# A change to a kernel

A Trainium2 kernel in raw Bass. Each change is traced through the code before it is run; then its result is given, and at the end why.

## The inputs

From the reference program:

~~~python
D_MODEL = 1024
BATCH = 1
SEQ = 256
DEPTH = 1
N_MEM = 256
D_LRU = D_MODEL // 2
LRU_BLOCKS = 8
LRU_BLOCK_DIM = D_LRU // LRU_BLOCKS
CONV_WIDTH = 4
LRU_C = 8.0
D_ATTN = D_MODEL - D_LRU
ATTN_HEADS = 8
ATTN_HEAD_DIM = D_ATTN // ATTN_HEADS
MOBA_BLOCK = 256
MOBA_TOPK = 3
MOBA_Q_CHUNK = 16
D_IN = 2 * D_LRU + 3 * D_ATTN
CROSS_HEADS = 4
CROSS_HEAD_DIM = D_MODEL // CROSS_HEADS
PEER_KEYS = 128
PEER_EXPERTS = PEER_KEYS * PEER_KEYS
PEER_HEADS = 8
PEER_TOPK = 16
PEER_QDIM = 256
PEER_HALF = PEER_QDIM // 2
PEER_TOKEN_CHUNK = 128
PEER_V_SCALE = 0.5
EPS = 1e-6
NEG = -1e30
kernel_name = "hymba_rglru_moba_peer_block"
_drawn_inputs = setup_inputs
def setup_inputs(seed: int = 0) -> dict:
    key = jax.random.key(seed)
    ks = jax.random.split(key, 32)
    def normal(k, shape, scale):
        return jax.random.normal(k, shape, jnp.float32) * scale
    def gain(k, shape):
        return 1.0 + normal(k, shape, 0.02)
    L = DEPTH
    u_a = jax.random.uniform(ks[8], (L, D_LRU), jnp.float32, minval=0.9, maxval=0.999)
    p_a = u_a ** (1.0 / LRU_C)
    lru_lambda = jnp.log(p_a) - jnp.log1p(-p_a)
    return {
        "x": normal(ks[0], (BATCH, SEQ, D_MODEL), 1.0),
        "mem": normal(ks[1], (BATCH, N_MEM, D_MODEL), 1.0),
        "ln_mix_g": gain(ks[2], (L, D_MODEL)),
        "w_in": normal(ks[3], (L, D_MODEL, D_IN), D_MODEL ** -0.5),
        "conv_w": normal(ks[4], (L, CONV_WIDTH, D_LRU), CONV_WIDTH ** -0.5),
        "conv_b": normal(ks[5], (L, D_LRU), 0.01),
        "lru_wa": normal(ks[6], (L, LRU_BLOCKS, LRU_BLOCK_DIM, LRU_BLOCK_DIM), LRU_BLOCK_DIM ** -0.5),
        "lru_ba": normal(ks[7], (L, D_LRU), 0.01),
        "lru_wx": normal(ks[9], (L, LRU_BLOCKS, LRU_BLOCK_DIM, LRU_BLOCK_DIM), LRU_BLOCK_DIM ** -0.5),
        "lru_bx": normal(ks[10], (L, D_LRU), 0.01),
        "lru_lambda": lru_lambda,
        "gn_lru_g": gain(ks[11], (L, D_LRU)),
        "gn_attn_g": gain(ks[12], (L, D_ATTN)),
        "w_out": normal(ks[13], (L, D_MODEL, D_MODEL), D_MODEL ** -0.5),
        "ln_cross_g": gain(ks[14], (L, D_MODEL)),
        "ln_mem_g": gain(ks[15], (L, D_MODEL)),
        "w_cq": normal(ks[16], (L, D_MODEL, D_MODEL), D_MODEL ** -0.5),
        "w_ck": normal(ks[17], (L, D_MODEL, D_MODEL), D_MODEL ** -0.5),
        "w_cv": normal(ks[18], (L, D_MODEL, D_MODEL), D_MODEL ** -0.5),
        "w_co": normal(ks[19], (L, D_MODEL, D_MODEL), D_MODEL ** -0.5),
        "ln_ffn_g": gain(ks[20], (L, D_MODEL)),
        "peer_wq": normal(ks[21], (L, D_MODEL, PEER_HEADS * PEER_QDIM), D_MODEL ** -0.5),
        "peer_subkeys": normal(ks[22], (L, PEER_HEADS, 2, PEER_KEYS, PEER_HALF), PEER_HALF ** -0.5),
        "peer_u": normal(ks[23], (L, PEER_EXPERTS, D_MODEL), D_MODEL ** -0.5),
        "peer_v": normal(ks[24], (L, PEER_EXPERTS, D_MODEL), PEER_V_SCALE),
        "ln_final_g": gain(ks[25], (D_MODEL,)),
    }
def setup_inputs(seed=0):
    import zlib
    import numpy as np
    out = dict(_drawn_inputs(seed))
    spreads = {}
    factors = {'lru_ba': 8.0,
     'lru_bx': 6.934,
     'gn_lru_g': 2.789,
     'ln_cross_g': 7.406,
     'ln_mem_g': 6.05,
     'ln_final_g': 7.841,
     'ln_ffn_g': 8.0}
    for name, (base, spread) in spreads.items():
        noise = np.random.default_rng([zlib.crc32(name.encode()), seed]).standard_normal(out[name].shape)
        drawn = base * np.exp(spread * noise) if base else spread * noise
        out[name] = __import__('jax').numpy.asarray(drawn.astype(out[name].dtype))
    for name, factor in factors.items():
        out[name] = (out[name] * factor).astype(out[name].dtype)
    return out
~~~

## The kernel

This version passes the check below. Parts that the changes do not touch are left out, as marked.

~~~python
from contextlib import ExitStack
import concourse.bass as bass
from concourse import mybir
F32 = mybir.dt.float32
F32R = mybir.dt.float32r
U32 = mybir.dt.uint32
ALU = mybir.AluOpType
ACT = mybir.ActivationFunctionType
X = mybir.AxisListType.X
XY = mybir.AxisListType.XY
ds = bass.ds
P = 128
T, D = 256, 1024
TT, DC = T // P, D // P
LC = 4
HEADS, DH = 8, 64
CHEADS, CDH = 4, 256
PH, TOPK, KEYS = 8, 16, 128
CONV = 4
EPS = 1e-6
NEG = -1e30
LOWEST = -3.0e38
# ... lines 23 to 29 stand in the diff
NPAR = _at
UNITS = ([("w_in", WCOL * i, "cols") for i in range(8)] + [("w_in", WCOL * i, "rows") for i in range(8, 10)]
         + [("w_ck", WCOL * i, "cols") for i in range(4)] + [("w_cv", WCOL * i, "rows") for i in range(3)]
# ... lines 33 to 37 left out
WRAW = 4
POOL_LOW = (U_CQ, U_PQ)
# ... lines 40 to 48 stand in the diff
SETS = ((0, 0, 64, 8), (0, 64, 64, 8), (1, 0, 32, 4), (1, 32, 32, 4))
BATCHES = ((0, 0, 1), (0, 1, 3), (0, 3, 5), (0, 5, PH), (1, 0, PH))
EARLY = 2
PARTS0 = 14
# ... lines 53 to 59 stand in the diff
        def at(name, off, shape, dt=F32):
            return nc.alloc_sbuf_tensor_at(name, [P] + shape, dt, offset=base + off)
# ... lines 62 to 94 stand in the diff
        eq = at("eq", m, [2, TOPK, TOPK])
        rwork = at("rwork", m + 2 * K, [P])
        topv = at("topv", m + 2 * K + 512, [3, TOPK])
        topi = at("topi", m + 2 * K + 704, [3, TOPK], U32)
        posu = at("posu", m + 2 * K + 896, [2, TOPK], U32)
        dest = at("dest", m + 3 * K + 512, [PH * TOPK])
# ... lines 101 to 103 left out
        tcol = at("tcol", m, [8]); m += 32
# ... lines 105 to 113 left out
        xs = at("xs", 88 * K, [TT, D])
# ... lines 115 to 129 left out
        bank = [ctx.enter_context(nc.psum_tensor(f"bank{i}", [P, 512], F32)) for i in range(4, 8)]
        acc = ctx.enter_context(nc.psum_tensor("acc", [P, 4, 512], F32))
        SS, RS = 0, 16
        ND = 32
        SP = 48
# ... lines 135 to 144 stand in the diff
        s_sq, s_var, s_std, s_t0, s_res, s_xs, s_tr, s_th, s_tl = (sem(n) for n in (
            "s_squares", "s_variance", "s_deviation", "s_tile0_mm", "s_residual", "s_scaled", "s_transposed", "s_t_high", "s_t_low"))
        s_rcp = sem("s_reciprocal")
        s_pool, s_dve = sem("s_pool_chain"), sem("s_dve_chain")
        s_spe, s_spc = sem("s_softplus_exp"), sem("s_softplus_done")
        s_cv, s_lg, s_sg, s_at, s_b2, s_sqr, s_y = (sem(n) for n in (
# ... lines 151 to 158 left out
        s_sca = [sem(f"s_scattered{i}") for i in range(len(SETS))]
        s_kt, s_kte = sem("s_key_cols_mm"), sem("s_key_cols")
        s_oi, s_ojq, s_oja, s_gm, s_gw, s_fx = (sem(n) for n in (
            "s_onehot_i", "s_sq_distance", "s_onehot_j", "s_route_mm", "s_route_placed", "s_late_gelu_used"))
        s_wb = [sem(f"s_wmap{i}") for i in range(2)]
# ... lines 164 to 172 stand in the diff
        def rows(ap):
            return ap.rearrange("(t p) d -> p t d", p=P)
        wd = {n: a.rearrange("(c p) n -> p c n", p=P) for n, a in w.items()}
        vd = v.rearrange("(i q j) d -> q i j d", i=KEYS, j=2)
# ... lines 177 to 199 left out
        def eslot(k, part, second):
            return (hl[:, 0], hl[:, 1], hl2, hl3v if second else hl3u)[k][:, part]
        wz = wmap.rearrange("(p a n) o -> p a (n o)", p=P, n=512)
        wm = wmap.rearrange("(i j t) o -> i j (t o)", i=KEYS, t=WT)
# ... lines 204 to 210 stand in the diff
        @block.sync
        def _(sp):
            for t in range(TT):
                sp.dma_start(xr[:, t], x[P * t:P * t + P, :]).then_inc(s_x[t], 16)
            sp.dma_start(pars[:], par).then_inc(s_par, 16)
            sp.dma_start(wraw[:, 0, 0:4], wd["w_in"][:, 0:4, 0:WCOL]).then_inc(s_w0, 16)
            sp.dma_start(wraw[:, 0, 4:8], wd["w_in"][:, 4:8, 0:WCOL]).then_inc(s_wr[0], 16)
            def unit(u):
# ... lines 219 to 221 left out
                sp.dma_start(wraw[:, u % WRAW], wd[name][:, :, c0:c0 + WCOL]).then_inc(s_wr[u % WRAW], 16)
            unit(1)
# ... lines 224 to 230 stand in the diff
                    sp.dma_start(bd[q, k, :, q], src[half::2].rearrange("m d e -> d m e")).then_inc(s_bd, 16)
            for u in range(WRAW, NU):
                unit(u)
                if u % 2 == 0 and u // 2 - U_CK // 2 in range(NZERO):
                    z = (u - U_CK) // 2
                    n = KEYS * WT // 512 // NZERO
                    sp.dma_start(wz[:, z * n:z * n + n], zeros[:].unsqueeze(1).broadcast_to([P, n, 512])).then_inc(s_zero, 16)
                if u == U_CO + 1:
                    sp.dma_start(keys[:], keys_t).then_inc(s_keys, 16)
# ... lines 240 to 273 stand in the diff
            nc.gpsimd.memset(zeros[:], 0.0).then_inc(s_const, 1)
            nc.gpsimd.memset(ident[:], 0.0).then_inc(s_pool, 1)
# ... lines 276 to 281 left out
            nc.gpsimd.affine_select(out=mask[:, P:3 * P], in_=mask[:, P:3 * P], compare_op=ALU.is_ge, fill=NEG, base=P,
                                    pattern=[[-1, 2 * P]], channel_multiplier=1).then_inc(s_const, 1)
            nc.gpsimd.iota(iota[:], pattern=[[1, P]], base=0, channel_multiplier=0,
                           allow_small_or_imprecise_dtypes=True).then_inc(s_const, 1)
            nc.gpsimd.memset(ones[:], 1.0).then_inc(s_const, 1)
# ... lines 287 to 292 stand in the diff
            pool.wait_ge(s_gss, 1)
            add(r_[:, 0], r_[:, 1]).then_inc(s_gad, 1)
            add(r_[:, 2], r_[:, 3]).then_inc(s_gad, 1)
            pool.wait_ge(s_gad, 2)
            add(r_[:, 0], r_[:, 2]).then_inc(s_gad, 1)
# ... lines 298 to 306 left out
            for b, (t, h0, h1) in enumerate(BATCHES):
                pool.wait_ge(s_gr, b + 1)
                for h in range(h0, h1):
                    for k in (2 * t, 2 * t + 1):
                        nr = SETS[k][3]
                        if h:
                            pool.wait_ge(s_sca[k], 16 * nr * h)
                        for r in range(nr):
                            nc.gpsimd.indirect_dma_start(
                                out=wmap, out_offset=bass.IndirectOffsetOnAxis(ap=set_ranks(widx, k)[:, h, r:r + 1], axis=0),
                                in_=set_ranks(gate, k)[:, h, r:r + 1], in_offset=None, compute_op=ALU.add).then_inc(s_sca[k], 16)
# ... lines 318 to 332 stand in the diff
                act.wait_ge(s_wr[u % WRAW], 16 * (u // WRAW + 1))
                if u >= 2:
                    act.wait_ge(s_wmm, u - 1)
                nc.scalar.activation(wsp[:, u % 2, 0], wraw[:, u % WRAW], ACT.Copy).then_inc(s_wh, 1)
# ... lines 337 to 341 left out
            def take_out(u):
                act.wait_ge(s_wmm, u + 1)
                dst = unit_dst(u)
# ... lines 345 to 353 left out
            def squares(n, t, src, junk):
                nc.scalar.activation(junk[:, t], src[:, t], ACT.Square,
                                     accum_out=stat[:, SS + 2 * n + t:SS + 2 * n + t + 1]).then_inc(s_sq, 1)
            def split0(c0, c1):
                return nc.scalar.activation(wsp[:, 0, 0, c0:c1], wraw[:, 0, c0:c1], ACT.Copy)
            def t_high(k, gain, dst):
                for c in range(DC):
                    if c % 2 == 0:
                        act.wait_ge(s_tr, 4 * k + c // 2 + 1)
                    nc.scalar.activation(dst[:, c, 0], bank[c // 2][:, T * (c % 2):T * (c % 2) + T], ACT.Copy,
                                         scale=pcol(gain, c)).then_inc(s_th, 1)
# ... lines 365 to 386 left out
            act.wait_ge(s_par, 16)
            t_high(0, "ln_mix", xt)
            w_high(1)
            act.wait_ge(s_mem, 16)
# ... lines 391 to 397 stand in the diff
            for mch in range(LC):
                nc.scalar.activation(cv_[:, mch], cx[:, mch, 0:T], ACT.Identity, scale=pcol("conv_w", mch),
                                     bias=pcol("conv_b", mch)).then_inc(s_cv, 1)
# ... lines 401 to 530 left out
            def split_high(k, landed, free, ready, second=False):
                if landed is not None:
                    act.wait_ge(s_raw[k], landed)
                if free is not None:
                    act.wait_ge(*free)
# ... lines 536 to 548 stand in the diff
                    act.wait_ge(s_gm, g - 1)
                for k in range(GRP):
                    last = nc.scalar.activation(oh_j[:, slot, k], iota[:], ACT.Square, scale=-1.0,
                                                bias=kt3[:, 1, t0 + k:t0 + k + 1])
# ... lines 553 to 555 left out
            for u in range(U_PQ, NU):
# ... lines 557 to 563 left out
                if u > U_PQ + 5:
# ... lines 565 to 575 stand in the diff
                landed = 16 * ((j + 4) // 4 + 1)
                if j < KEYS - 4:
# ... lines 578 to 580 left out
                if exps < len(BATCHES) and j == batch_key(exps) + 2:
                    gate_exp(exps)
# ... lines 583 to 613 stand in the diff
            chain = [0]
            def link(ins):
                chain[0] += 1
                ins.then_inc(s_dve, 1)
                dve.wait_ge(s_dve, chain[0])
# ... lines 619 to 664 left out
                    V.scalar_tensor_tensor(cv_[:, mch], cx[:, mch, s:s + T], pcol("conv_w", LC * s + mch), cv_[:, mch],
                                           ALU.mult, ALU.add).then_inc(s_cv, 1)
# ... lines 667 to 812 left out
            def split_low(k, ready, have, second=False):
                dve.wait_ge(*have)
                V.tensor_tensor(eslot(k, 1, second), raw[:, k // 2, k % 2], eslot(k, 0, second).bitcast(F32),
                                ALU.subtract).then_inc(ready, 1)
# ... lines 817 to 829 left out
            def route_part(n, part):
# ... lines 831 to 840 left out
                else:
                    V.tensor_scalar(posu[:, 0], topi[:, 2], 4, None, ALU.logical_shift_right)
                    link(V.tensor_scalar(posu[:, 1], topi[:, 2], 15, None, ALU.bitwise_and))
                    link(V.tensor_tensor(eq[:].rearrange("p a k b -> p (a k) b"),
                                         flat(posu[:]).unsqueeze(2).broadcast_to([P, 2 * TOPK, TOPK]),
                                         iota[:, 0:TOPK].unsqueeze(1).broadcast_to([P, 2 * TOPK, TOPK]), ALU.is_equal))
                    link(V.tensor_tensor(eq[:], eq[:], topi[:, 0:2].unsqueeze(2).broadcast_to([P, 2, TOPK, TOPK]), ALU.mult))
# ... lines 848 to 857 stand in the diff
                to = dest[:, ks].rearrange("p (h k) -> p h k", k=TOPK)
                gs = stat[:, GS:GS + n]
# ... lines 860 to 865 stand in the diff
                        p, src, rs = slice(nt * r, nt * r + nt), slice(t0, t0 + nt), slice(nr * r, nr * r + nr)
                        V.tensor_copy(set_ranks(gate, k)[p, h0:h1], ex[src, :, rs])
                        last = V.tensor_copy(set_ranks(widx, k)[p, h0:h1], to[src, :, rs])
                last.then_inc(s_gr, 1)
            def onehots_i(g):
                t0, slot = group_token(g) - HT, g % 2
# ... lines 872 to 878 left out
            def place(g):
                dve.wait_ge(s_gm, g + 1)
                j0, c = ROUTE0 + 2 * g, P + group_token(g)
                dve.wait_ge(s_ua, j0)
                w = bank[2 + g % 2][:].rearrange("p (t j) -> p j t", t=GRP)
                aw = act_w[:, :, c:c + GRP]
                V.tensor_copy(aw[:, j0:KEYS], w[:, j0:KEYS])
                V.tensor_tensor(aw[:, 0:j0], w[:, 0:j0], aw[:, 0:j0], ALU.mult).then_inc(s_gw, 1)
            def late_gelu(j):
# ... lines 888 to 897 stand in the diff
                    gates(0)
# ... lines 899 to 904 left out
            for k in (1, 2, 3):
                split_low(k, s_ul, (s_uh, k + 1))
# ... lines 907 to 916 stand in the diff
                    split_low_halves(j % 4, s_ul, (s_uh, j + 5))
                elif j < KEYS - 4:
# ... lines 919 to 931 left out
                if j == ROUTE0 - 2:
                    dve.wait_ge(s_kte, 1)
# ... lines 934 to 955 stand in the diff
                for t in range(TT):
# ... lines 957 to 962 left out
            def unit(u, xin, fresh=None, part=(0, DC)):
# ... lines 964 to 969 left out
                kind = UNITS[u][2]
                wh, wl = wsp[:, u % 2, 0], wsp[:, u % 2, 1]
                for k in range(2):
                    q = slice(P * k, P * k + P)
                    groups = ((0, LC), (LC, DC)) if kind == "groups" else ((0, DC),)
                    for g, (c0, c1) in enumerate(groups):
                        dst = acc[:, 2 * (u % 2) + k, WCOL * g:WCOL * g + WCOL]
# ... lines 977 to 1006 left out
            def head_pv(h):
# ... lines 1008 to 1010 left out
                    pe.wait_ge(s_pve, h)
# ... lines 1012 to 1018 stand in the diff
            transposes(1, mr)
            unit(2, xt)
            unit(3, xt)
            pe.wait_ge(s_bd, 64)
            pe.wait_ge(s_cv, CONV * LC)
# ... lines 1024 to 1115 left out
            def key_scores(h):
# ... lines 1117 to 1119 left out
                for t in range(TT):
                    for a in range(2):
                        c = T * t + KEYS * a
# ... lines 1123 to 1141 stand in the diff
                for c in range(DC):
                    pe.matmul(dst, uh[:, c], xt[:, c, 0], start=(c == 0), stop=False)
# ... lines 1144 to 1155 left out
            def route(g):
                slot = g % 2
# ... lines 1158 to 1164 left out
            for j in range(WEAVE, KEYS):
# ... lines 1166 to 1168 left out
                if j == WEAVE:
                    pe.wait_ge(s_gr, len(BATCHES))
                    pe.wait_ge(s_ua, WEAVE)
                    for k in range(3):
                        last = pe.transpose(bank[2][:, P * k:P * k + P], krow[:, 1, k], ident[:])
# ... lines 1174 to 1201 stand in the diff
    from concourse.bass_utils import run_bass_kernel_spmd as run
    def chunks(a, n):
        return np.asarray(a).reshape(-1, n, P).transpose(2, 0, 1).reshape(P, -1)
# ... lines 1205 to 1211 stand in the diff
    arrays = {
# ... lines 1213 to 1226 stand in the diff
~~~

## The check

Each version is built for the chip and then run in the instruction-level simulator with its race detector on. The run must end, and the outputs must be finite and agree with the reference within bounds. A version can fail by a data race, a semaphore race, a deadlock, NaN or inf, wrong values, a read of memory that it has not written, or a refusal by the build. The simulator fills memory that was never written with NaN and refuses most reads of bytes that still belong to an earlier tile.

## Change 1, to the kernel above

~~~diff
--- before.py
+++ after.py
@@ -23,7 +23,7 @@
 WCOL = 256
 PAR = {}
 _at = 0
-for _name, _n in (("ln_mix", DC), ("ln_mem", DC), ("ln_cross", DC), ("ln_ffn", DC), ("gn_lru", LC), ("gn_attn", LC),
+for _name, _n in (("ln_mix", DC), ("ln_mem", DC), ("ln_cross", DC), ("ln_ffn", DC), ("gn_lru", LC), ("gn_attn", LC), ("ln_final", DC),
                   ("conv_w", CONV * LC), ("conv_b", LC), ("ba", LC), ("bx", LC), ("lam", LC)):
     PAR[_name] = (_at, _n)
     _at += _n
@@ -40,9 +40,14 @@
 ACT_SCALED = ((2, 1), (3, 0))
 DVE_EVAC = set(range(U_OUT, U_CV3)) | set(range(U_CO, U_PQ))
 GRP = 4
-HT = P // 2
-NGRP = HT // GRP
+NS = 32
+DT = T - NS
+HT = P - 2 * NS
+OT = 32
+NGRP = OT // GRP
 WT = P + HT
+NSD = NS * PH * TOPK // P
+FMA0, NVG = 34, 3
 NZERO = 6
 WBK = 2
 NWB = KEYS // WBK
@@ -53,7 +58,7 @@
 HALVES = 72
 WEAVE = 92
 ROUTE0 = 95
-def build(nc, x, mem, par, wa, wx, w, keys_t, u_t, v, g_final, wmap, out):
+def build(nc, x, mem, par, wa, wx, w, keys_t, u_t, v, wmap, adump, xres, out):
     ctx = ExitStack()
     with ctx:
         base = 16512
@@ -62,33 +67,45 @@
         def sem(name):
             return ctx.enter_context(nc.semaphore(name))
         K = 1024
-        act_w = at("act_w", 0, [KEYS, T])
+        act_s = at("act_s", 0, [KEYS, NS])
+        act_w = at("act_w", 16 * K, [KEYS, DT])
+        vg = at("vg", 0, [NVG, D])
+        acc_s = at("acc_s", 12 * K, [D])
+        fin = at("fin", 16 * K, [DC, T])
+        ysq = at("ysq", 24 * K, [DC, T])
+        rst = at("rst", 32 * K, [T])
         xr = at("xr", 128 * K, [TT, D])
         xt = at("xt", 136 * K, [DC, 2, T], F32R)
         raw = at("raw", 152 * K, [2, 2, D])
         hl = at("hl", 168 * K, [2, 2, D], F32R)
         hl2 = at("hl2", 128 * K, [2, D], F32R)
         hl3v = at("hl3v", 136 * K, [2, D], F32R)
-        gfin = at("gfin", 146 * K, [D])
-        fin = at("fin", 96 * K, [TT, D])
+        xr2 = at("xr2", 144 * K, [TT, D])
         m = 184 * K
         ident = at("ident", m, [P]); m += 512
         iota = at("iota", m, [P]); m += 512
-        pars = at("pars", m, [NPAR]); m += 288
+        pars = at("pars", m, [NPAR]); m += 320
         ones = at("ones", m, [8]); m += 32
         stat = at("stat", m, [112]); m += 448
         oh_at = m
         hl3u = at("hl3u", m, [2, D], F32R)
+        whl2 = at("whl2", m, [4, 2, DT], F32R)
         m += 8 * K
-        whl = at("whl", m, [4, 2, T], F32R)
+        whl = at("whl", m, [4, 2, DT], F32R)
         mask = at("mask", m, [3 * P])
         krow = at("krow", m, [TT, 3, P])
         zeros = at("zeros", m + 4 * K, [512])
         oh_i = at("oh_i", m, [2, GRP, P])
         oh_j = at("oh_j", m + 4 * K, [2, GRP, P])
         m += 8 * K
-        kt3 = at("kt3", m, [3, HT])
-        late = at("late", m + 768, [2, HT])
+        kt3 = at("kt3", m, [3, OT])
+        gate_s = at("gate_s", m + 384, [NSD])
+        idx_v = at("idx_v", m + 512, [NSD], U32)
+        idx_a = at("idx_a", m + 640, [NSD], U32)
+        late = at("late", m + 768, [2, OT])
+        aw_s = at("aw_s", m + 1024, [NSD])
+        w_s = at("w_s", m + 1152, [NSD])
+        sel = at("sel", m + 4352, [NS])
         wblk = at("wblk", m + 1280, [2, WBK, WT])
         cand = at("cand", m, [256])
         candw = at("candw", m + K, [256])
@@ -135,10 +152,10 @@
         QS = 96
         WARM = 104
         GS = 72
-        s_par, s_mem, s_bd, s_keys, s_gf, s_out = (sem(n) for n in (
-            "s_par", "s_mem", "s_bd", "s_keys", "s_gf", "s_out"))
+        s_par, s_mem, s_bd, s_keys, s_xd, s_xr2, s_out = (sem(n) for n in (
+            "s_par", "s_mem", "s_bd", "s_keys", "s_residual_stored", "s_residual_back", "s_out"))
         s_x = [sem(f"s_x{i}") for i in range(TT)]
-        s_w0, s_w0h, s_w0l, s_warm, s_yt = (sem(n) for n in ("s_w0_first", "s_w0_first_high", "s_w0_first_low", "s_warm", "s_y_tile0"))
+        s_w0, s_w0h, s_w0l, s_warm, s_yc = (sem(n) for n in ("s_w0_first", "s_w0_first_high", "s_w0_first_low", "s_warm", "s_y_chunk"))
         s_wr = [sem(f"s_wraw{i}") for i in range(WRAW)]
         s_wh, s_wl, s_wlp, s_wmm, s_weva, s_wevd = (sem(n) for n in ("s_w_high", "s_w_low", "s_w_low_pool", "s_w_mm", "s_w_evac_act", "s_w_evac_dve"))
         s_const = sem("s_const")
@@ -164,9 +181,12 @@
         s_A = sem("s_weighed")
         s_raw = [sem(f"s_raw{i}") for i in range(4)]
         s_uh, s_ul, s_um, s_ua = (sem(n) for n in ("s_u_high", "s_u_low", "s_u_mm", "s_u_gelu"))
-        s_seed = sem("s_seed")
+        s_ad, s_ag, s_ws, s_fma, s_al = (sem(n) for n in (
+            "s_act_dumped", "s_act_gathered", "s_sparse_weights", "s_sparse_fma", "s_al_sums"))
+        s_vg = [sem(f"s_v_rows{i}") for i in range(NVG)]
+        s_one, s_ysp = sem("s_ones_square"), sem("s_y_sparse")
         s_vh, s_vl, s_Wh, s_Wl, s_vm = (sem(n) for n in ("s_v_high", "s_v_low", "s_a_high", "s_a_low", "s_v_mm"))
-        s_fs, s_fv, s_fd, s_fin = (sem(n) for n in ("s_fin_squares", "s_fin_var", "s_fin_dev", "s_fin"))
+        s_ya, s_fs, s_ss, s_fd, s_fin = (sem(n) for n in ("s_y_added", "s_fin_squares", "s_fin_sums", "s_fin_dev", "s_fin"))
         def pcol(name, c, n=1):
             o = PAR[name][0] + c
             return pars[:, o:o + n]
@@ -204,7 +224,14 @@
         def ubank(j):
             return bank[j % 4] if j < WEAVE else bank[j % 2]
         def group_token(g):
-            return P - GRP * (g + 1)
+            return HT + OT - GRP * (g + 1)
+        def wslots(p):
+            return (whl if p % 4 < 2 else whl2)[:, 2 * (p % 2):2 * (p % 2) + 2]
+        def fma_step(c):
+            return FMA0 + c * (KEYS - 4 - FMA0) // NSD
+        ones_sq = iota
+        def vbank(c):
+            return acc[:, c] if c < 4 else bank[c - 4]
         def placed(j):
             return GRP * max(0, min(NGRP, (j - ROUTE0) // 2 + 1))
         block = ctx.enter_context(nc.Block())
@@ -224,7 +251,7 @@
             sp.dma_start(mr[:], rows(mem)).then_inc(s_mem, 16)
             for u in range(2, WRAW):
                 unit(u)
-            sp.wait_ge(s_const, 10)
+            sp.wait_ge(s_const, 11)
             for k, src in enumerate((wa, wx)):
                 for half in range(2):
                     q = slice(64 * half, 64 * half + 64)
@@ -240,34 +267,43 @@
             sp.wait_ge(s_pv, 8 + 4)
             for k in range(4):
                 sp.dma_start(raw[:, k // 2, k % 2], u_t[k // 2][:, k % 2]).then_inc(s_raw[k], 16)
-            with sp.Fori(1, KEYS // 4) as it:
-                for k in range(4):
-                    sp.wait_ge(s_ul, it * 4 - 4 + (k + 1))
-                    sp.dma_start(raw[:, k // 2, k % 2],
-                                 u_t[ds(it * 2 + k // 2, 1)].rearrange("o p j d -> (o p) j d")[:, k % 2]).then_inc(s_raw[k], 16)
+            sp.wait_ge(s_res, 2 * TT)
+            sp.dma_start(rows(xres), xr[:]).then_inc(s_xd, 16)
+            ad = adump.rearrange("(i j t) o -> i j (t o)", i=KEYS, t=NS)
+            def dump(j0, j1):
+                sp.wait_ge(s_ua, j1)
+                sp.dma_start(ad[:, j0:j1], act_s[:, j0:j1]).then_inc(s_ad, 16)
+            for j in range(4, KEYS):
+                sp.wait_ge(s_ul, j - 3)
+                sp.dma_start(raw[:, j // 2 % 2, j % 2], u_t[j // 2][:, j % 2]).then_inc(s_raw[j % 4], 16)
+                if j in (40, 72, 104):
+                    dump(j - 40, j - 8)
+                if j == 126:
+                    dump(96, 120)
             for k in range(4):
                 sp.wait_ge(s_ul, KEYS - 4 + k + 1)
                 sp.dma_start(raw[:, k // 2, k % 2], vd[k // 2][:, k % 2]).then_inc(s_raw[k], 16)
             sp.wait_ge(s_rt, TT * PH)
             for k, (_, _, _, nr) in enumerate(SETS):
                 sp.wait_ge(s_sca[k], 16 * nr * PH)
-            for q in range(2):
-                sp.dma_start(wblk[:, q], wm[:, WBK * q:WBK * q + WBK]).then_inc(s_wb[q], 16)
+            def weights(p):
+                if p >= 2:
+                    sp.wait_ge(s_A, p - 1)
+                sp.dma_start(wblk[:, p % 2], wm[:, WBK * p:WBK * p + WBK]).then_inc(s_wb[p % 2], 16)
+            for p in range(4):
+                weights(p)
+            dump(120, KEYS)
             sp.wait_ge(s_um, KEYS)
-            sp.dma_start(gfin[:], g_final.rearrange("(o d) -> o d", o=1).broadcast_to([P, D])).then_inc(s_gf, 16)
-            with sp.Fori(1, KEYS // 4) as it:
-                for q in range(2):
-                    for k in (2 * q, 2 * q + 1):
-                        sp.wait_ge(s_vl, it * 4 - 4 + (k + 1))
-                        sp.dma_start(raw[:, q, k % 2],
-                                     vd[ds(it * 2 + q, 1)].rearrange("o i j d -> (o i) j d")[:, k % 2]).then_inc(s_raw[k], 16)
-                    sp.wait_ge(s_A, it * 2 + q - 1)
-                    sp.dma_start(wblk[:, q], wm[:, ds(it * (2 * WBK) + WBK * q, WBK)]).then_inc(s_wb[q], 16)
-            for t in range(TT):
-                for n in range(2):
-                    sp.wait_ge(s_fin, 2 * t + n + 1)
-                    sp.dma_start(out[P * t:P * t + P, 512 * n:512 * n + 512], fin[:, t, 512 * n:512 * n + 512]).then_inc(s_out, 16)
-            sp.wait_ge(s_out, 2 * 16 * TT)
+            sp.dma_start(xr2[:], rows(xres)).then_inc(s_xr2, 16)
+            for j in range(4, KEYS):
+                sp.wait_ge(s_vl, j - 3)
+                sp.dma_start(raw[:, j // 2 % 2, j % 2], vd[j // 2][:, j % 2]).then_inc(s_raw[j % 4], 16)
+                if j % 2 and (j + 3) // 2 < NWB:
+                    weights((j + 3) // 2)
+            for c in range(DC):
+                sp.wait_ge(s_fin, c + 1)
+                sp.dma_start(out[P * c:P * c + P, :], fin[:, c]).then_inc(s_out, 16)
+            sp.wait_ge(s_out, 16 * DC)
         @block.gpsimd
         def _(pool):
             nc.gpsimd.memset(bd[:].rearrange("p a b c -> p (a b c)"), 0.0).then_inc(s_const, 1)
@@ -287,6 +323,7 @@
             for t in range(TT):
                 nc.gpsimd.iota(tcol[:, t:t + 1], pattern=[[1, 1]], base=P * t, channel_multiplier=1,
                                allow_small_or_imprecise_dtypes=True).then_inc(s_const, 1)
+            nc.gpsimd.memset(tcol[:, 3:4], EPS).then_inc(s_const, 1)
             nc.gpsimd.memset(cx[:, :, 0:CONV - 1], 0.0).then_inc(s_const, 1)
             def add(dst, src):
                 return nc.gpsimd.tensor_tensor(dst, dst, src, ALU.add)
@@ -318,15 +355,21 @@
             def weigh(b, q):
                 aw = act_w[:, ds(b * WBK, WBK), 0:WT]
                 nc.gpsimd.tensor_tensor(aw, aw, wblk[:, q], ALU.mult).then_inc(s_A, 1)
-            for b in range(2):
-                pool.wait_ge(s_ua, WBK * b + WBK)
-                pool.wait_ge(s_wb[b], 16)
-                weigh(b, b)
-            pool.wait_ge(s_ua, KEYS)
-            with pool.Fori(1, NWB // 2) as it:
-                for q in range(2):
-                    pool.wait_ge(s_wb[q], it * 16 + 16)
-                    weigh(it * 2 + q, q)
+            for p in range(4):
+                pool.wait_ge(s_ua, WBK * p + WBK)
+                pool.wait_ge(s_wb[p % 2], 16 * (p // 2 + 1))
+                weigh(p, p % 2)
+            pool.wait_ge(s_gm, NGRP)
+            nc.gpsimd.memset(ones_sq[:], 1.0).then_inc(s_one, 1)
+            pool.wait_ge(s_ad, 16 * 5)
+            for c in range(NSD):
+                nc.gpsimd.indirect_dma_start(out=aw_s[:, c:c + 1], out_offset=None, in_=adump,
+                                             in_offset=bass.IndirectOffsetOnAxis(ap=idx_a[:, c:c + 1], axis=0)).then_inc(s_ag, 16)
+            for c in range(NSD):
+                if c >= NVG:
+                    pool.wait_ge(s_fma, c - NVG + 1)
+                nc.gpsimd.indirect_dma_start(out=vg[:, c % NVG], out_offset=None, in_=v,
+                                             in_offset=bass.IndirectOffsetOnAxis(ap=idx_v[:, c:c + 1], axis=0)).then_inc(s_vg[c % NVG], 16)
         @block.scalar
         def _(act):
             def w_high(u):
@@ -391,7 +434,7 @@
             for t in range(TT):
                 squares(1, t, mr, kct[:].rearrange("p (t c) n -> p t (c n)", t=TT))
                 tile_deviation(1, t)
-            act.wait_ge(s_const, 10)
+            act.wait_ge(s_const, 11)
             for u in (0, 1):
                 unit(u)
             act.wait_ge(s_weva, 2)
@@ -536,13 +579,13 @@
                 nc.scalar.activation(eslot(k, 0, second), raw[:, k // 2, k % 2], ACT.Copy).then_inc(ready, 1)
             def gelu(j):
                 act.wait_ge(s_um, j + 1)
-                aw, n = act_w[:, ds(j, 1)].rearrange("p o t -> p (o t)"), placed(j)
-                last = nc.scalar.activation(aw[:, 0:T - n], ubank(j)[:, 0:T - n], ACT.Gelu)
+                n = placed(j)
+                nc.scalar.activation(act_w[:, j, 0:DT - n], ubank(j)[:, 0:DT - n], ACT.Gelu)
                 if n:
                     if j >= ROUTE0 + 2:
                         act.wait_ge(s_fx, j - ROUTE0 - 1)
-                    last = nc.scalar.activation(late[:, j % 2, 0:n], ubank(j)[:, T - n:T], ACT.Gelu)
-                last.then_inc(s_ua, 1)
+                    nc.scalar.activation(late[:, j % 2, 0:n], ubank(j)[:, DT - n:DT], ACT.Gelu)
+                nc.scalar.activation(act_s[:, j], ubank(j)[:, DT:T], ACT.Gelu).then_inc(s_ua, 1)
             def onehots_j(g):
                 t0, slot = group_token(g) - HT, g % 2
                 if g >= 2:
@@ -565,11 +608,12 @@
                     split_high(u - U_PQ - 6, 16, None, s_uh)
             key_rows(PH - 1)
             for k in (2, 3):
-                split_high(k, 16, (s_seed, 1) if k == 2 else None, s_uh)
+                split_high(k, 16, (s_xd, 16) if k == 2 else None, s_uh)
             gate_exp(1)
             act.wait_ge(s_zero, 16 * NZERO)
-            def a_high(j, slot):
-                nc.scalar.activation(whl[:, slot, 0], act_w[:, ds(j, 1)].rearrange("p o t -> p (o t)"), ACT.Copy).then_inc(s_Wh, 1)
+            def a_high(p):
+                act.wait_ge(s_A, p + 1)
+                nc.scalar.activation(wslots(p)[:, :, 0], act_w[:, 2 * p:2 * p + 2], ACT.Copy).then_inc(s_Wh, 1)
             exps = EARLY
             for j in range(KEYS):
                 gelu(j)
@@ -583,31 +627,32 @@
                     exps += 1
                 if j == WEAVE:
                     act.wait_ge(s_kt, 1)
-                    nc.scalar.activation(kt3[:], bank[2][:, 0:3 * P].rearrange("p (a t) -> p a t", a=3)[:, :, HT:P], ACT.Copy).then_inc(s_kte, 1)
+                    nc.scalar.activation(kt3[:], bank[2][:, 0:3 * P].rearrange("p (a t) -> p a t", a=3)[:, :, HT:HT + OT], ACT.Copy).then_inc(s_kte, 1)
                     act.wait_ge(s_kte, 1)
                 if j + 2 in range(ROUTE0, ROUTE0 + 2 * NGRP, 2):
                     onehots_j((j + 2 - ROUTE0) // 2)
                 if j == KEYS - 2:
                     act.wait_ge(s_gw, NGRP)
-                    for k in range(4):
-                        if k % WBK == 0:
-                            act.wait_ge(s_A, k // WBK + 1)
-                        a_high(k, k)
+                    for p in range(2):
+                        a_high(p)
             split_high(3, 16 * (KEYS // 4 + 1), (s_um, KEYS), s_vh, second=True)
+            for p in (2, 3):
+                a_high(p)
             act.wait_ge(s_fx, KEYS - ROUTE0)
-            with act.Fori(0, KEYS // 4 - 1) as it:
-                for k in range(4):
-                    split_high(k, (it + 2) * 16 + 16 * (KEYS // 4), (s_vm, it * 4 + (k + 1)), s_vh, second=True)
-                    if k % WBK == 0:
-                        act.wait_ge(s_A, it * (4 // WBK) + (4 // WBK + k // WBK + 1))
-                    a_high(it * 4 + (k + 4), k)
+            for j in range(KEYS - 4):
+                split_high(j % 4, 16 * (KEYS // 4 + (j + 4) // 4 + 1), (s_vm, j + 1), s_vh, second=True)
+                if j % 2 and (j + 7) // 2 < NWB:
+                    a_high((j + 7) // 2)
             warm_sqrt()
-            for t in range(TT):
-                act.wait_ge(*((s_yt, 1) if t == 0 else (s_vm, KEYS)))
-                nc.scalar.activation(xs[:, t].rearrange("p (a n) -> p a n", a=2), acc[:, 2 * t:2 * t + 2, :], ACT.Square,
-                                     accum_out=stat[:, SS + t:SS + t + 1]).then_inc(s_fs, 1)
-                act.wait_ge(s_fv, t + 1)
-                nc.scalar.activation(stat[:, RS + t:RS + t + 1], stat[:, SS + t:SS + t + 1], ACT.Sqrt).then_inc(s_fd, 1)
+            act.wait_ge(s_Wl, NWB)
+            for c in range(DC):
+                act.wait_ge(s_al, c + 1)
+                nc.scalar.activation(fin[:, c], vbank(c)[:, DT:T + DT], ACT.Copy).then_inc(s_ysp, 1)
+            for c in range(DC):
+                act.wait_ge(s_ya, c + 1)
+                nc.scalar.activation(ysq[:, c], fin[:, c], ACT.Square).then_inc(s_fs, 1)
+            act.wait_ge(s_ss, 1)
+            nc.scalar.activation(rst[:], acc[:, 0, 0:T], ACT.Sqrt, bias=tcol[:, 3:4], scale=1.0 / D).then_inc(s_fd, 1)
         @block.vector
         def _(dve):
             V = nc.vector
@@ -848,10 +893,18 @@
                     ks = slice(TOPK * h, TOPK * h + TOPK)
                     link(V.tensor_reduce(krow[:, t, 0:2, ks], eq[:], X, ALU.add))
                     V.tensor_scalar(krow[:, t, 2, ks], topv[:, 2], topv[:, 2, 0:1], None, ALU.subtract).then_inc(s_rt, 1)
+            def sparse_rows(dst, src):
+                nr = NSD // PH
+                to, fr = (a.rearrange("p (h k) -> p h k", h=PH) for a in (dst[:], src[:]))
+                for r in range(TOPK // nr):
+                    last = V.tensor_copy(to[NS * r:NS * r + NS], fr[P - NS:P, :, nr * r:nr * r + nr])
+                link(last)
             def gates(b):
                 t, h0, h1 = BATCHES[b]
                 n, ks = h1 - h0, slice(TOPK * h0, TOPK * h1)
                 link(V.scalar_tensor_tensor(dest[:, ks], krow[:, t, 0, ks], float(KEYS), krow[:, t, 1, ks], ALU.mult, ALU.add))
+                if t == 1:
+                    sparse_rows(idx_v, dest)
                 link(V.tensor_scalar(dest[:, ks], dest[:, ks], float(WT), tcol[:, t:t + 1], ALU.mult, ALU.add))
                 dve.wait_ge(s_ge, b + 1)
                 ex = krow[:, t, 2, ks].rearrange("p (h k) -> p h k", k=TOPK)
@@ -860,6 +913,9 @@
                 link(V.tensor_reduce(gs, ex, X, ALU.add))
                 link(V.reciprocal(gs, gs))
                 link(V.tensor_tensor(ex, ex, gs.unsqueeze(2).broadcast_to([P, n, TOPK]), ALU.mult))
+                if t == 1:
+                    sparse_rows(gate_s, krow[:, t, 2])
+                    link(V.tensor_scalar(idx_a[:], idx_v[:], float(NS), tcol[:, 2:3], ALU.mult, ALU.add))
                 for k in (2 * t, 2 * t + 1):
                     _, t0, nt, nr = SETS[k]
                     for r in range(TOPK // nr):
@@ -888,10 +944,15 @@
                 n = placed(j)
                 dve.wait_ge(s_gw, n // GRP)
                 dve.wait_ge(s_ua, j + 1)
-                V.tensor_tensor(act_w[:, j, T - n:T], act_w[:, j, T - n:T], late[:, j % 2, 0:n], ALU.mult).then_inc(s_fx, 1)
+                V.tensor_tensor(act_w[:, j, DT - n:DT], act_w[:, j, DT - n:DT], late[:, j % 2, 0:n], ALU.mult).then_inc(s_fx, 1)
             def route_parts(p0, p1):
                 for p in range(p0, p1):
                     route_part(p // 4, p % 4)
+            for r in range(P // NS):
+                q = slice(NS * r, NS * r + NS)
+                last = V.tensor_scalar(tcol[q, 2:3], tcol[q, 0:1], float(-NS * r), None, ALU.add)
+            link(last)
+            V.tensor_scalar(sel[:], iota[:, 0:NS], tcol[:, 2:3], None, ALU.is_equal)
             for u in range(U_PQ, NU - 2):
                 unit(u)
                 if u == U_PQ + 4:
@@ -907,10 +968,25 @@
             route_parts(12, PARTS0)
             gates(1)
             dve.wait_ge(s_zero, 16 * NZERO)
-            def a_low(j, slot):
-                dve.wait_ge(s_Wh, j + 1)
-                V.tensor_tensor(whl[:, slot, 1], act_w[:, ds(j, 1)].rearrange("p o t -> p (o t)"), whl[:, slot, 0].bitcast(F32),
-                                ALU.subtract).then_inc(s_Wl, 1)
+            def a_low(p):
+                dve.wait_ge(s_Wh, p + 1)
+                V.tensor_tensor(wslots(p)[:, :, 1], act_w[:, 2 * p:2 * p + 2], wslots(p)[:, :, 0].bitcast(F32), ALU.subtract).then_inc(s_Wl, 1)
+            def weigh(p):
+                dve.wait_ge(s_wb[p % 2], 16 * (p // 2 + 1))
+                aw = act_w[:, 2 * p:2 * p + 2, 0:WT]
+                V.tensor_tensor(aw, aw, wblk[:, p % 2], ALU.mult).then_inc(s_A, 1)
+            def sparse_fma(c):
+                if c == 0:
+                    dve.wait_ge(s_ag, 16 * NSD)
+                    V.tensor_tensor(w_s[:], gate_s[:], aw_s[:], ALU.mult).then_inc(s_ws, 1)
+                    dve.wait_ge(s_ws, 1)
+                dve.wait_ge(s_vg[c % NVG], 16 * (c // NVG + 1))
+                w = w_s[:, c:c + 1]
+                if c:
+                    dve.wait_ge(s_fma, c)
+                    V.scalar_tensor_tensor(acc_s[:], vg[:, c % NVG], w, acc_s[:], ALU.mult, ALU.add).then_inc(s_fma, 1)
+                else:
+                    V.tensor_scalar(acc_s[:], vg[:, 0], w, None, ALU.mult).then_inc(s_fma, 1)
             parts, batches = PARTS0, EARLY
             for j in range(KEYS):
                 if HALVES <= j < KEYS - 4:
@@ -934,22 +1010,29 @@
                 if j + 2 in range(ROUTE0, ROUTE0 + 2 * NGRP, 2):
                     onehots_i((j + 2 - ROUTE0) // 2)
                 if j == KEYS - 2:
-                    for k in range(4):
-                        a_low(k, k)
+                    for p in range(2):
+                        a_low(p)
             split_low(3, s_vl, (s_vh, 4), second=True)
-            with dve.Fori(0, KEYS // 4 - 1) as it:
-                for k in range(4):
-                    split_low(k, s_vl, (s_vh, it * 4 + (k + 5)), second=True)
-                    a_low(it * 4 + (k + 4), k)
-            dve.wait_ge(s_gf, 16)
-            for t in range(TT):
-                dve.wait_ge(s_fs, t + 1)
-                V.tensor_scalar(stat[:, SS + t:SS + t + 1], stat[:, SS + t:SS + t + 1], 1.0 / D, EPS, ALU.mult, ALU.add).then_inc(s_fv, 1)
-                dve.wait_ge(s_fd, t + 1)
-                link(V.reciprocal(stat[:, RS + t:RS + t + 1], stat[:, RS + t:RS + t + 1]))
-                for n in range(2):
-                    V.scalar_tensor_tensor(fin[:, t, 512 * n:512 * n + 512], acc[:, 2 * t + n, :], stat[:, RS + t:RS + t + 1],
-                                           gfin[:, 512 * n:512 * n + 512], ALU.mult, ALU.mult).then_inc(s_fin, 1)
+            for p in (2, 3):
+                a_low(p)
+            c = 0
+            for j in range(KEYS - 4):
+                if j % 2 and (j + 7) // 2 < NWB:
+                    weigh((j + 7) // 2)
+                split_low(j % 4, s_vl, (s_vh, j + 5), second=True)
+                if j % 2 == 0 and 4 <= (j + 6) // 2 < NWB:
+                    a_low((j + 6) // 2)
+                if c < NSD and j == fma_step(c):
+                    sparse_fma(c)
+                    c += 1
+            for c in range(DC):
+                dve.wait_ge(s_ysp, c + 1)
+                dve.wait_ge(s_yc, c + 1)
+                V.tensor_tensor(fin[:, c, NS:T], vbank(c)[:, 0:DT], fin[:, c, NS:T], ALU.add).then_inc(s_ya, 1)
+            dve.wait_ge(s_fd, 1)
+            link(V.reciprocal(rst[:], rst[:]))
+            for c in range(DC):
+                V.scalar_tensor_tensor(fin[:, c], fin[:, c], pcol("ln_final", c), rst[:], ALU.mult, ALU.mult).then_inc(s_fin, 1)
         @block.tensor
         def _(pe):
             def transposes(n, src):
@@ -1012,7 +1095,7 @@
                 vh = slice(DH * h, DH * h + DH)
                 pe.matmul(bank[OUB][half, 0:T], v_sb[:, 0, vh], ptr[:, h % 2, 0:T], start=True, stop=False)
                 pe.matmul(bank[OUB][half, P:T], v_sb[:, 1, vh], ptr[:, h % 2, T:T + P], start=False, stop=True).then_inc(s_pv, 1)
-            pe.wait_ge(s_const, 10)
+            pe.wait_ge(s_const, 11)
             transposes(0, xs)
             unit(0, xt, (s_tl, 0))
             unit(1, xt)
@@ -1123,19 +1206,12 @@
                         last = pe.matmul(bank[h % 4][:, c:c + KEYS], qpt[:, 2 * h + a, P * t:P * t + P], keys[:, 2 * h + a],
                                          start=True, stop=True)
                 last.then_inc(s_ks, 1)
-            def seed(t):
-                for n in range(2):
-                    last = pe.matmul(acc[:, 2 * t + n], ident[:], xr[:, t, 512 * n:512 * n + 512], start=True, stop=False,
-                                     skip_group_check=True)
-                return last
             for u in range(U_PQ + 1, NU):
                 unit(u, xt)
                 if u < NU - 1:
                     key_scores(u - U_PQ - 1)
             key_scores(PH - 2)
-            seed(0)
             key_scores(PH - 1)
-            seed(1).then_inc(s_seed, 1)
             def u_key(slot, dst):
                 uh = eslot(slot, 0, False).rearrange("p (c i) -> p c i", c=DC)
                 ul = eslot(slot, 1, False).rearrange("p (c i) -> p c i", c=DC)
@@ -1174,28 +1250,70 @@
                     last.then_inc(s_kt, 1)
                 if j in range(ROUTE0, ROUTE0 + 2 * NGRP, 2):
                     route((j - ROUTE0) // 2)
-            def v_wait(j):
+            def v_key(k, first=False, final=False):
+                vh, vl = eslot(k % 4, 0, True), eslot(k % 4, 1, True)
+                whole = (whl if k % 8 < 4 else whl2)[:, k % 4]
+                for c in range(DC):
+                    if first and c == 4:
+                        pe.wait_ge(s_ua, KEYS)
+                        pe.wait_ge(s_gw, NGRP)
+                    q = slice(P * c, P * c + P)
+                    both = vbank(c).rearrange("p (a t) -> p a t", a=2)[:, :, 0:DT]
+                    pe.matmul(both, vh[:, q], whole, start=first, stop=False, skip_group_check=True)
+                    last = pe.matmul(both[:, 0], vl[:, q], whole[:, 0], start=False, stop=False, skip_group_check=True)
+                    if final:
+                        last.then_inc(s_al, 1)
+                return last
+            def v_chunk(k, c):
+                vh, vl = eslot(k % 4, 0, True), eslot(k % 4, 1, True)
+                ah, al = whl2[:, k % 4, 0], whl2[:, k % 4, 1]
+                q = slice(P * c, P * c + P)
+                for a, b in ((ah, vh), (al, vh), (ah, vl)):
+                    last = pe.matmul(vbank(c)[:, 0:DT], b[:, q], a, start=False, stop=False, skip_group_check=True)
+                return last
+            def square_sum(c):
+                pe.wait_ge(s_fs, c + 1)
+                return pe.matmul(acc[:, 0, 0:T], ones_sq[:], ysq[:, c], start=c == 0, stop=c == DC - 1, skip_group_check=True)
+            def seed():
+                pe.wait_ge(s_xr2, 16)
+                for c in range(DC):
+                    for t in range(TT):
+                        pe.matmul(vbank(c)[:, P * t:P * t + P], xr2[:, t, P * c:P * c + P], ident[:], start=False, stop=False,
+                                  skip_group_check=True)
+            def sparse_sums():
+                pe.wait_ge(s_fma, NSD)
+                for c in range(DC):
+                    pe.matmul(vbank(c)[:, DT:T], acc_s[:, P * c:P * c + P], sel[:], start=False, stop=False,
+                                     skip_group_check=True)
+            for j in range(8):
                 pe.wait_ge(s_vl, j + 1)
-                pe.wait_ge(s_Wl, j + 1)
-            def v_tile(slot, t, last_key=False):
-                vh, vl = eslot(slot, 0, True), eslot(slot, 1, True)
-                ah, al = whl[:, slot, 0, P * t:P * t + P], whl[:, slot, 1, P * t:P * t + P]
-                for k, (a, b) in enumerate(((ah, vh), (ah, vl), (al, vh))):
-                    for n in range(2):
-                        last = pe.matmul(acc[:, 2 * t + n], a, b[:, 512 * n:512 * n + 512], start=False,
-                                         stop=last_key and k == 2, skip_group_check=True)
-                return last
-            with pe.Fori(0, KEYS // 4 - 1) as it:
-                for slot in range(4):
-                    v_wait(it * 4 + slot)
-                    v_tile(slot, 0)
-                    v_tile(slot, 1).then_inc(s_vm, 1)
-            for slot in range(4):
-                v_wait(KEYS - 4 + slot)
-                last = v_tile(slot, 0, slot == 3)
-            last.then_inc(s_yt, 1)
-            for slot in range(4):
-                v_tile(slot, 1, slot == 3).then_inc(s_vm, 1)
+                pe.wait_ge(s_Wl, j // 2 + 1)
+                v_key(j, first=j == 0).then_inc(s_vm, 1)
+            seed()
+            with pe.Fori(1, KEYS // 8 - 1) as it:
+                for k in range(8):
+                    pe.wait_ge(s_vl, it * 8 + (k + 1))
+                    pe.wait_ge(s_Wl, it * 4 + (k // 2 + 1))
+                    v_key(k).then_inc(s_vm, 1)
+            for j in range(KEYS - 8, KEYS - 2):
+                if j == KEYS - 3:
+                    sparse_sums()
+                pe.wait_ge(s_vl, j + 1)
+                pe.wait_ge(s_Wl, j // 2 + 1)
+                last = v_key(j, final=j == KEYS - 3)
+                if j < KEYS - 4:
+                    last.then_inc(s_vm, 1)
+            pe.wait_ge(s_vl, KEYS)
+            pe.wait_ge(s_Wl, NWB)
+            pe.wait_ge(s_one, 1)
+            for c in range(DC):
+                pe.wait_ge(s_ysp, c + 1)
+                v_chunk(KEYS - 2, c)
+                v_chunk(KEYS - 1, c).then_inc(s_yc, 1)
+                if c >= 2:
+                    square_sum(c - 2)
+            square_sum(DC - 2)
+            square_sum(DC - 1).then_inc(s_ss, 1)
 def kernel(**inputs):
     import numpy as np
     import concourse.bacc as bacc
@@ -1205,7 +1323,7 @@
     i = {k: np.asarray(a) for k, a in inputs.items()}
     par = np.concatenate([
         chunks(i["ln_mix_g"][0], DC), chunks(i["ln_mem_g"][0], DC), chunks(i["ln_cross_g"][0], DC), chunks(i["ln_ffn_g"][0], DC),
-        chunks(i["gn_lru_g"][0], LC), chunks(i["gn_attn_g"][0], LC), chunks(i["conv_w"][0], LC), chunks(i["conv_b"][0], LC),
+        chunks(i["gn_lru_g"][0], LC), chunks(i["gn_attn_g"][0], LC), chunks(i["ln_final_g"], DC), chunks(i["conv_w"][0], LC), chunks(i["conv_b"][0], LC),
         chunks(i["lru_ba"][0], LC), chunks(i["lru_bx"][0], LC), chunks(i["lru_lambda"][0], LC)], axis=1)
     u_t = i["peer_u"][0].reshape(KEYS, KEYS // 2, 2, DC, P).transpose(1, 4, 2, 3, 0).reshape(KEYS // 2, P, 2, D)
     keys_t = i["peer_subkeys"][0].reshape(2 * PH, KEYS, P).transpose(2, 0, 1)
@@ -1213,14 +1331,15 @@
         "x": i["x"][0], "mem": i["mem"][0], "par": par, "wa": i["lru_wa"][0], "wx": i["lru_wx"][0],
         "w_in": i["w_in"][0], "w_ck": i["w_ck"][0], "w_cv": i["w_cv"][0], "w_out": i["w_out"][0], "w_cq": i["w_cq"][0],
         "w_co": i["w_co"][0], "w_pq": i["peer_wq"][0], "keys_t": keys_t, "u_t": u_t, "v": i["peer_v"][0],
-        "g_final": i["ln_final_g"],
     }
     arrays = {k: np.ascontiguousarray(a) for k, a in arrays.items()}
     nc = bacc.Bacc("TRN2", target_bir_lowering=False, num_devices=1)
     ap = {k: nc.dram_tensor(k, a.shape, mybir.dt.from_np(a.dtype), kind="ExternalInput").ap() for k, a in arrays.items()}
     wmap = nc.dram_tensor("wmap", (KEYS * KEYS * WT, 1), F32, kind="Internal").ap()
-    out = nc.dram_tensor("out", (T, D), F32, kind="ExternalOutput").ap()
+    adump = nc.dram_tensor("adump", (KEYS * KEYS * NS, 1), F32, kind="Internal").ap()
+    xres = nc.dram_tensor("xres", (T, D), F32, kind="Internal").ap()
+    out = nc.dram_tensor("out", (D, T), F32, kind="ExternalOutput").ap()
     w = {k: ap[k] for k in ("w_in", "w_ck", "w_cv", "w_out", "w_cq", "w_co", "w_pq")}
-    build(nc, ap["x"], ap["mem"], ap["par"], ap["wa"], ap["wx"], w, ap["keys_t"], ap["u_t"], ap["v"], ap["g_final"], wmap, out)
+    build(nc, ap["x"], ap["mem"], ap["par"], ap["wa"], ap["wx"], w, ap["keys_t"], ap["u_t"], ap["v"], wmap, adump, xres, out)
     r = run(nc, [arrays], core_ids=[0])
-    return r.results[0]["out"].reshape(1, T, D)
+    return np.roll(r.results[0]["out"].reshape(D, T), -NS, axis=1).T.reshape(1, T, D)
~~~

### Trace

1. Hunks in order.
- PAR gains `ln_final`; `pars` slot 320 B.
- NS=32, DT=224, HT=64, OT=32, NGRP=8, WT=192, NSD=32, NVG=3.
- SBUF: `act_s`, `vg`, `acc_s` share 0..16K; `act_w` 16K..128K; `fin`, `ysq`, `rst` over `act_w`; `xr2` at 144K; `whl2` over `hl3u`; small sparse tiles and `sel` near `kt3`.
- New semaphores; `s_seed`, `s_gf`, `s_fv`, `s_yt` go.
- Helpers `wslots`, `fma_step`, `vbank` (acc 0..3, bank 0..3), `ones_sq = iota`.
- `s_const` 10 to 11 with an EPS memset.
- Sync: `xres` store and reload, five dumps of `act_s`, unrolled loads, output by chunk.
- Pool: four weighs, ones memset, two gather loops.
- ACT: `gelu` in three parts, `a_high` per pair, new tail.
- DVE: `sparse_rows`, `sel`, `weigh`, `sparse_fma`, new tail.
- PE: transposed `v_key`, `seed`, `sparse_sums`, `v_chunk`, `square_sum`; host rolls by -NS.

2. Sizes. NPAR = 32+8+8+16+16 = 80 floats = 320 B, fits. `act_w` is 128·224·4 = 112K and ends at `xr`. With m the `kt3` base: `wblk` 2·2·192·4 = 3072 B ends at m+4352, where `sel` begins. Base plus `sel` end: 16512 + 188416 + 1824 + 16384 + 4480 = 227616, under 229376. The zero fill has n = 128·192/512/6 = 8, exact.

3. Do the dumps race the `vg` gathers on the bytes of `act_s`? The dumps are (0,32), (32,64), (64,96), (96,120), (120,128), each behind `sp.wait_ge(s_ua, j1)`. `pool.wait_ge(s_ad, 16 * 5)` is the full count and precedes both gather loops. `acc_s` is first written after `s_ag` = 16·32, also the full count. Both overlays are closed.

4. Does `dump(96,120)` deadlock at j=126? It needs gelu(119), hence key 119 in `raw`, loaded long before. Sync then runs `weights(2)` behind `s_A` ≥ 1: the pool's weigh(0) needs `s_ua` ≥ 2 and `s_wb[0]` 16, both met. ACT at j=126 needs `s_A` ≥ 2, met by weights(0), weights(1). `dump(120,128)` needs gelu(127), which follows. No cycle arises.

5. `s_A` has two producers: the pool gives 1..4, DVE gives 5 onward. Can DVE's weigh(4) land before the pool's weigh(3)? In DVE order `a_low(3)` comes first and waits `s_Wh` ≥ 4, given by `a_high(3)` after `act.wait_ge(s_A, 4)`. So the pool's four are complete first. DVE's weigh(p) runs at j=2p-7: p=4 at j=1, p=63 at j=119. Sync issues weights(p) at its j=2p-3, which is behind `s_vl` ≥ 2p-6 (`j - 3`).

6. Is that `s_vl` value reachable before DVE's weigh(p)? Take p=4. Sync j=5 waits `s_vl` ≥ 2, which the four early second-phase splits supply (count 4). Step 5's comparison needs DVE's count: before loop step j, `s_vl` = 4+j. At j=2p-7 this is 2p-3 ≥ 2p-6, so the load is issued. Sync's `s_A` ≥ p-1 covers weigh(p-2), the previous reader of that `wblk` slot. The chain advances.

7. Slots of `wslots(p)`. `a_high(p)` at ACT j=2p-7 follows `split_high` with `s_vm` ≥ 2p-6, so keys up to 2p-7 are consumed; the slot's previous pair p-4 holds keys 2p-8 and 2p-7. `a_low(p)` at DVE j=2p-6 waits `s_Wh` ≥ p+1. PE key k waits `s_Wl` ≥ k//2+1; DVE's split at j needs `s_vm` ≥ j+1, key j, pair j//2, long produced. `whl2` over `hl3u` is first written after `(s_um, KEYS)`. `whl` over `oh_i`/`oh_j` follows `s_gw` ≥ NGRP. These close.

8. `xr` to `xres`. `s_res` ≥ 4 precedes the store, and `(s_xd, 16)` guards `hl2` overwriting `xr`. Is the reload ordered after the store's completion? It follows `sp.wait_ge(s_um, KEYS)`, and key 2's matmuls depend on that `split_high`, which waited on `s_xd`. `xr2` 144K..152K lies in `xt`, dead after `s_um` = KEYS, and clear of `hl3v` 136K..144K.

9. PSUM in `v_key`. `both` writes columns 0..223 and 256..479, 448 in one bank, with `start=first`. The Trainium skill, "PSUM — Partial Sum Buffer", states that a first matmul clears the bits of the whole bank but not the data. So columns 224..255 have clear bits; `seed` with t=1 adds on 128..223 and overwrites on 224..255, which is the wanted result. `sparse_sums` adds there afterwards. Banks 4..7 wait `s_ua` = KEYS and `s_gw` = NGRP at c=4.

10. The tail copy reads `vbank(c)[:, DT:T+DT]`, columns 224..479: 32 sparse tokens, then 224 low-part sums, into `fin[:, c]`. All of these columns were written. `s_al` comes from key 125, after `sparse_sums`. `v_chunk` adds the low part into 0..223 and waits `s_ysp` ≥ c+1. DVE adds 0..223 into `fin[:, c, 32:256]`. Token order is 224..255, 0..223; the roll by -32 restores it.

11. `fin` over `act_w`: 16K..24K is keys 0..9, long dead, and `s_Wl` ≥ NWB covers all readers. `square_sum(0)` restarts acc bank 0: it waits `s_fs` ≥ 1, after `s_ya` ≥ 1, after DVE's read of that bank. The Sqrt reads it behind `s_ss`.

12. `ones_sq` overwrites `iota` after `s_gm` ≥ 8. The one-hots finish before route(7). `route_part` reads of `iota` finish before `s_gr` = 5, which PE awaits at WEAVE, before route. `sel` read `iota` earlier on DVE, ahead of linked work.

13. Are `sel` (written before the `U_PQ` units), `gate_s`, `idx_v`, `idx_a` clobbered? `cand` spans m..m+1K, `candw` to 2K, `dest` ends at m+4096, and `eq` has its own m. Lines 101 to 103 are left out, so the place of `gate`, `widx` and `eq` cannot be fixed. `gate_s`, `idx_v` and `idx_a` lie inside `cand`, but are written in gates of t=1, the last batch, after all routing parts. `late` at m+768 and `wblk` come later. The pool's gathers reach `idx_a` through `s_gm`, behind `s_gr`; `link` completes the write before that increment.

14. Operand legality. `sparse_rows` copies partitions 96..127 to 32r..32r+31 with one input, as the gate copies do with shifted slices; each start is a quadrant. `idx_a` = expert·32 + p%32 < 2^24, matching `(i j t)`. `idx_v` = i·128+j matches the rows of `v`. `s_vg` waits are per slot, reuse guarded by `s_fma` ≥ c-2. `fma_step` runs 34..121, strictly rising, so all 32 fire before j=124; PE's wait at key 125 needs `s_vm` up to 122 only, given by key 121.

15. Coverage: tokens 0..191 by `wmap`, 192..223 by routing groups (`place` column 128+group_token = 192..220, rows 64..95 of tile 1), 224..255 sparse. The last group is placed at j=109.

16. Weighing: no printed line shows a certain fault. The riskiest new access is the ACT copy of columns 224..479 between PE writes to the same bank, closed by `act.wait_ge(s_al, c + 1)` and `pe.wait_ge(s_ysp, c + 1)`. A possible race on unseen placements near `sel` is the residual risk. The forecast is a pass.

Verdict before the run: it passes the check (chance of passing: 66 in 100).

### Result

The version passed the check. It also gave the right result on a Trainium2 chip.

## Why change 1 passed

A near version failed with a data race:

~~~text
PsumBankConflict: PSUM bank conflict (core 0): Activation READ(acc) and the earlier PE WRITE(acc) both use PSUM bank 4, partitions 0-31, and nothing orders them: the earlier instruction is PE instruction #7186 and engine Activation is only synchronized with PE instructions through #7183.
Prior Instruction I-9933 :  PE Matmult out=[dt.float32@acc_set:[[2048, 128], [1, 224]]] in=[dt.float32r@whl2_69_set+896:[[1792, 128], [1, 224]], dt.float32r@hl2_60_set+1024:[[2048, 128], [1, 128]]] start_tensor_calc=False stop_tensor_calc=False tile_size=(128, 128) tile_position=(0, 0) 
[cut]
~~~

From that version to this one (the hunks that bear on the fault; 2 others are left out):

~~~diff
--- before.py
+++ after.py
@@ -645,8 +645,7 @@
                     a_high((j + 7) // 2)
             warm_sqrt()
-            act.wait_ge(s_vm, KEYS - 2)
-            act.wait_ge(s_sum, 1)
             act.wait_ge(s_Wl, NWB)
             for c in range(DC):
+                act.wait_ge(s_al, c + 1)
                 nc.scalar.activation(fin[:, c], vbank(c)[:, DT:T + DT], ACT.Copy).then_inc(s_ysp, 1)
             for c in range(DC):
@@ -1261,13 +1260,19 @@
                     q = slice(P * c, P * c + P)
                     both = vbank(c).rearrange("p (a t) -> p a t", a=2)[:, :, 0:DT]
-                    if narrow:
-                        pe.matmul(both[:, 0], vh[:, q], whole[:, 0], start=False, stop=False, skip_group_check=True)
-                        pe.matmul(both[:, 0], vh[:, q], whole[:, 1], start=False, stop=False, skip_group_check=True)
-                    else:
-                        pe.matmul(both, vh[:, q], whole, start=first, stop=False, skip_group_check=True)
-                    last = pe.matmul(both[:, 0], vl[:, q], whole[:, 0], start=False, stop=final, skip_group_check=True)
+                    pe.matmul(both, vh[:, q], whole, start=first, stop=False, skip_group_check=True)
+                    last = pe.matmul(both[:, 0], vl[:, q], whole[:, 0], start=False, stop=False, skip_group_check=True)
                     if final:
-                        last.then_inc(s_yc, 1)
+                        last.then_inc(s_al, 1)
                 return last
+            def v_chunk(k, c):
+                vh, vl = eslot(k % 4, 0, True), eslot(k % 4, 1, True)
+                ah, al = whl2[:, k % 4, 0], whl2[:, k % 4, 1]
+                q = slice(P * c, P * c + P)
+                for a, b in ((ah, vh), (al, vh), (ah, vl)):
+                    last = pe.matmul(vbank(c)[:, 0:DT], b[:, q], a, start=False, stop=False, skip_group_check=True)
+                return last
+            def square_sum(c):
+                pe.wait_ge(s_fs, c + 1)
+                return pe.matmul(acc[:, 0, 0:T], ones_sq[:], ysq[:, c], start=c == 0, stop=c == DC - 1, skip_group_check=True)
             def seed():
                 pe.wait_ge(s_xr2, 16)
@@ -1279,7 +1284,6 @@
                 pe.wait_ge(s_fma, NSD)
                 for c in range(DC):
-                    last = pe.matmul(vbank(c)[:, DT:T], acc_s[:, P * c:P * c + P], sel[:], start=False, stop=False,
+                    pe.matmul(vbank(c)[:, DT:T], acc_s[:, P * c:P * c + P], sel[:], start=False, stop=False,
                                      skip_group_check=True)
-                last.then_inc(s_sum, 1)
             for j in range(8):
                 pe.wait_ge(s_vl, j + 1)
@@ -1292,17 +1296,23 @@
                     pe.wait_ge(s_Wl, it * 4 + (k // 2 + 1))
                     v_key(k).then_inc(s_vm, 1)
-            for j in range(KEYS - 8, KEYS):
-                if j == KEYS - 2:
+            for j in range(KEYS - 8, KEYS - 2):
+                if j == KEYS - 3:
                     sparse_sums()
                 pe.wait_ge(s_vl, j + 1)
                 pe.wait_ge(s_Wl, j // 2 + 1)
-                last = v_key(j, narrow=j >= KEYS - 2, final=j == KEYS - 1)
-                if j < KEYS - 1:
+                last = v_key(j, final=j == KEYS - 3)
+                if j < KEYS - 4:
                     last.then_inc(s_vm, 1)
+            pe.wait_ge(s_vl, KEYS)
+            pe.wait_ge(s_Wl, NWB)
             pe.wait_ge(s_one, 1)
             for c in range(DC):
-                pe.wait_ge(s_fs, c + 1)
-                last = pe.matmul(acc[:, 0, 0:T], ones_sq[:], ysq[:, c], start=c == 0, stop=c == DC - 1, skip_group_check=True)
-            last.then_inc(s_ss, 1)
+                pe.wait_ge(s_ysp, c + 1)
+                v_chunk(KEYS - 2, c)
+                v_chunk(KEYS - 1, c).then_inc(s_yc, 1)
+                if c >= 2:
+                    square_sum(c - 2)
+            square_sum(DC - 2)
+            square_sum(DC - 1).then_inc(s_ss, 1)
 def kernel(**inputs):
     import numpy as np
~~~

The tail shares each `vbank(c)` between PE and ACT: ACT copies columns 224..479 while keys 126 and 127 have still to add into columns 0..223. The deciding rule is from the Trainium skill, "PSUM — Partial Sum Buffer": two engines on one bank and quadrant collide even at disjoint columns. The message applies the same rule.

In the near version ACT waited `act.wait_ge(s_vm, KEYS - 2)` and `s_sum`, which order the copy after key 125 and `sparse_sums`. Nothing held PE back afterwards, so the `narrow` matmuls ran on into `both[:, 0]`. The message's write is 224 columns wide; `whl2` +896 is slot 2, high part (2·448), and `hl2` +1024 is the low part. That is likely the third matmul of key 126, chunk 0: #7186 lies three after #7183, likely the matmul carrying `s_sum`.

This version closes both sides per chunk. `act.wait_ge(s_al, c + 1)` puts the copy after key 125's last write to that bank, `sparse_sums()` having moved ahead of key 125. `pe.wait_ge(s_ysp, c + 1)` holds `v_chunk` until the copy ends. The near version on a chip: not run; the page measured errors and wrong reads for such pairs.

The trace in hindsight. Step 16 decided it, with step 10: it named the ACT copy of columns 224..479 and both closing waits, on `s_al` and `s_ysp`.

Step 13 is false in "`eq` has its own m" and in saying the place of `eq` "cannot be fixed". `eq = at("eq", m, ...)` directly follows `candw` with `m` unchanged, so it spans m..m+2048, over `gate_s`, `idx_v` and `idx_a`, and below `sel` at m+4352.

Steps 6 (four early splits), 12 (end of the one-hots), 13 ("after all routing parts") and 15 (j=109) rested on left-out lines. The result settles the doubt about placements near `sel`: no race was reported, and the chip's values were right.

To carry over. When a change lets ACT or DVE read part of a PSUM bank before the accumulation into that bank has ended, check for a wait on each side: the read after the last earlier matmul, and the next matmul after the read. Disjoint columns in one bank and quadrant do not separate the two engines.
